# A change to a kernel

A Trainium2 kernel in raw Bass. Each change is traced through the code before it is run; then its result is given, and at the end why.

## The inputs

From the reference program:

~~~python
D_MODEL = 1024
BATCH = 1
SEQ = 512
DEPTH = 2
SSM_GROUP = 16
N_GROUPS = D_MODEL // SSM_GROUP
SSM_STATE = 64
N_HEADS = 16
HEAD_DIM = D_MODEL // N_HEADS
ATTN_DIM = N_HEADS * HEAD_DIM
D_FF = 4 * D_MODEL
Q_BLOCK = 128
N_A_LAYERS = DEPTH // 2
N_B_LAYERS = DEPTH - N_A_LAYERS
RMS_EPS = 1e-6
DT_MIN = 1e-3
DT_MAX = 1e-1
DEPTH_2 = 1
MEM_LEN = 256
DIFF_HEADS = 8
DIFF_HEAD_DIM = 64
DIFF_V_DIM = 2 * DIFF_HEAD_DIM
DIFF_QK_WIDTH = DIFF_HEADS * 2 * DIFF_HEAD_DIM
DIFF_WIDTH = DIFF_HEADS * DIFF_V_DIM
CONV_WIDTH = D_MODEL
CONV_K = 3
MEM_HEADS = 4
MEM_HEAD_DIM = 256
MEM_WIDTH = MEM_HEADS * MEM_HEAD_DIM
N_BRANCH = 3
D_FF_2 = 4 * D_MODEL
NORM_EPS = 1e-6
MASK_VALUE = -1e30
SPLIT_SIZES = (DIFF_QK_WIDTH, DIFF_QK_WIDTH, DIFF_WIDTH, 3 * CONV_WIDTH, MEM_WIDTH, N_BRANCH * D_MODEL)
SPLIT_POINTS = tuple(int(v) for v in np.cumsum(SPLIT_SIZES)[:-1])
PROJ_WIDTH = int(sum(SPLIT_SIZES))
_drawn_inputs = setup_inputs
def setup_inputs(seed=0):
    out = dict(first_inputs(seed))
    for name, value in second_inputs(seed + 1).items():
        if name != "x":
            out[name + "_2"] = value
    return out
def setup_inputs(seed=0):
    import zlib
    import numpy as np
    out = dict(_drawn_inputs(seed))
    spreads = {}
    factors = {'ssm_a_re': 64.0,
     'norm_mem_g_2': 8.0,
     'q_norm_g_2': 6.577,
     'k_norm_g_2': 6.163,
     'lam_k1_2': 2.997,
     'lam_q2_2': 24.141,
     'lam_k2_2': 64.0,
     'subln_g_2': 11.855,
     'mq_norm_g_2': 8.0,
     'mk_norm_g_2': 8.0,
     'norm_mlp_g_2': 3.802}
    for name, (base, spread) in spreads.items():
        noise = np.random.default_rng([zlib.crc32(name.encode()), seed]).standard_normal(out[name].shape)
        drawn = base * np.exp(spread * noise) if base else spread * noise
        out[name] = __import__('jax').numpy.asarray(drawn.astype(out[name].dtype))
    for name, factor in factors.items():
        out[name] = (out[name] * factor).astype(out[name].dtype)
    return out
~~~

## The kernel

This version passes the check below. Parts that the changes do not touch are left out, as marked.

~~~python
import math
from contextlib import ExitStack
import numpy as np
import concourse.bass as bass
from concourse import mybir
F32 = mybir.dt.float32
F32R = mybir.dt.float32r
ACT = mybir.ActivationFunctionType
ALU = mybir.AluOpType
AX = mybir.AxisListType
P = 128
D = 1024
L = 512
KC = D // P
TB = L // P
DFF = 4 * D
QUARTERS = DFF // D
EPS = 1e-6
G = 64
GC = 16
NS = 64
CH = P // GC
NK = L // CH
GB = 8
BATCHES = G // GB
# ... lines 26 to 30 left out
HD = 64
DH = 8
MH = 4
ML = 256
MB = ML // P
STAGES = [("glu", 16)]
for _m in ("mlp1", "mlp2", "mlp3"):
    if _m == "mlp2":
# ... lines 39 to 45 stand in the diff
for _n, _c in STAGES:
# ... lines 47 to 52 stand in the diff
PERS = [D, 256, 128]
# ... lines 54 to 56 left out
        self.at, self.idx, self.it, self.body = at, idx, it, body
    def done(self, d=0):
        n = self.at + d + 1
        return n if self.it is None else self.it * self.body + n
# ... lines 61 to 63 left out
    def chunk(self, per=1):
        n = self.idx // per
        return n if self.it is None else self.it * (self.body // per) + n
# ... lines 67 to 69 left out
    def up(self, sem, by=1):
        self.n[sem] = self.n.get(sem, 0) + by
        return self.now(sem)
    def now(self, sem, d=0):
        n = self.n.get(sem, 0) + d
        return n if self.it is None or not self.per.get(sem) else self.it * self.per[sem] + n
def loop(eng, cnt, times, per):
    before = {s: cnt.n.get(s, 0) for s in per}
# ... lines 78 to 84 left out
def slabs(eng, cnt, name, per, body=4, peel=0):
    first, count = FIRST[name], COUNT[name]
# ... lines 87 to 98 left out
def two_blocks(nc, a):
    ctx = ExitStack()
    base = 16512
    KB = 1024
    def at(name, off, shape, dt=F32):
        return nc.alloc_sbuf_tensor_at(name, [P] + list(shape), dt, offset=base + off)
    R = at("resid", 0, [KC, L])
    raw = at("w_raw", 16 * KB, [RAW, D])
    WH = at("w_hi", 32 * KB, [2, D], F32R)
    WL = at("w_lo", 40 * KB, [2, D], F32R)
    M = at("merged", 48 * KB, [KC, L])
    P1, P2, P3, P4 = (64 + 32 * i for i in range(4))
    XH, XL = at("x_hi", P1 * KB, [KC, L], F32R), at("x_lo", (P1 + 16) * KB, [KC, L], F32R)
    AH, AL = at("a_hi", P2 * KB, [KC, L], F32R), at("a_lo", (P2 + 16) * KB, [KC, L], F32R)
    QH, QL = at("q_hi", P3 * KB, [KC, L], F32R), at("q_lo", (P3 + 16) * KB, [KC, L], F32R)
    KH, KL = at("k_hi", P4 * KB, [KC, L], F32R), at("k_lo", (P4 + 16) * KB, [KC, L], F32R)
# ... lines 115 to 127 left out
    D_PL, D_PH = at("dif_pl", 53 * KB, [NE], F32R), at("dif_ph", 58 * KB, [NE], F32R)
# ... lines 129 to 139 stand in the diff
        so += nbytes
        assert so <= 192 * KB, so
        return at(name, so - nbytes, shape, dt)
    U = ss("ssm_u", G * NK * 4, [G, NK])
    V = ss("ssm_v", G * NK * 4, [G, NK])
    S = ss("ssm_s", G * NK * 4, [G, NK])
    soS = so - G * NK * 4
    Bre, Bim = (at(n, soS + i * G * GC * 4, [G, GC]) for i, n in enumerate(("b_re", "b_im")))
# ... lines 148 to 153 stand in the diff
    KP = ss("ssm_kp", 2 * GB * (2 * CH - 1) * GC * 4, [2, GB, 2 * CH - 1, GC])
# ... lines 155 to 166 left out
    so = 192 * KB
# ... lines 168 to 175 left out
    RB = sm("rms", [L])
    T, T2, SQ, ACC, PSQ = (sm(n, [L]) for n in ("t", "t2", "sq", "acc", "psq"))
    VAL = at("val", (P2 + 28) * KB, [L])
    ident = sm("ident", [P])
    onesd = sm("ones", [P])
    bo64 = sm("ones64", [P])
    bo16 = PSQ[:, 0:P]
    maskr, identr = sm("mask_r", [P], F32R), sm("ident_r", [P], F32R)
    VECT, COLT = sm("vecs", [len(VECS), KC]), sm("cols", [len(COLS)])
    vec = {n: VECT[:, i, :] for i, n in enumerate(VECS)}
    col = {n: COLT[:, i:i + 1] for i, n in enumerate(COLS)}
    lamv = at("lam_v", (P4 + 31) * KB, [4 * HD])
    mx, sums, rs = sm("mx", [2, TB]), sm("sums", [2, TB]), sm("rs", [2, TB])
    lam2, nlam, epsc = sm("lam2", [2]), sm("nlam", [1]), sm("epsc", [len(PERS) + 1])
    vec["final_mix"] = sm("final_mix", [KC])[:]
    MBUF = (T, VAL, at("val2", (P2 + 24) * KB, [L]), at("val3", (P2 + 30) * KB, [L]))
# ... lines 192 to 197 stand in the diff
        for i, n in enumerate(names.split()):
# ... lines 199 to 201 left out
    with ctx:
        LIN = [pb("lin0"), pb("lin1")]
        SCP = ctx.enter_context(nc.psum_tensor("sc", [P, 2 * 512], F32))
        SC = [SCP[:, 0:512], SCP[:, 512:1024], pb("sc2")]
        CS = [SC[0][:, 0:P], SC[2][:, 0:2 * P], SC[0][:, P:L], SC[1][:]]
        BANKS = ((3,), (2, 0), (1,))
        TRP = ctx.enter_context(nc.psum_tensor("tr", [P, 2 * 512], F32))
        TR = [TRP[:, 0:512], TRP[:, 512:1024], pb("tr2")]
        AUX = TR[2]
        MS = [SC[qb // 2][:, qb % 2 * ML:(qb % 2 + 1) * ML] for qb in range(TB)]
        MO = (SC[2], TR[2])
        XTP, YTP = (LIN[i][:].rearrange("p (j g) -> p j g", j=CH) for i in range(2))
        TW = SCP[:].rearrange("p (g j c) -> p g j c", g=GB, j=CH)
# ... lines 215 to 221 stand in the diff
        s_raw = [sem(f"raw_full{i}") for i in range(RAW)]
        s_hi, s_lo = sem("w_hi_done"), sem("w_lo_done")
        s_used, s_evac = sem("slab_used"), sem("slab_evac")
        s_x, s_hid = sem("x_ready"), sem("hid_ready")
        s_t, s_h = sem("t_ready"), sem("h_ready")
        s_step, s_astep, s_pstep = sem("dve_step"), sem("act_step"), sem("pool_step")
        s_in = [sem(f"in{i}") for i in range(7)]
        s_out = sem("out_written")
        s_ss, s_ms, s_v, s_rt = sem("sumsq_ready"), sem("meansq_ready"), sem("var_ready"), sem("root_ready")
        s_sig, s_sq, s_tp = sem("sig_ready"), sem("square_ready"), sem("transposed")
# ... lines 232 to 236 left out
        s_ph, s_pl, s_o, s_oh = sem("probs_hi"), sem("probs_lo"), sem("attn_out"), sem("attn_hi")
        s_tab, s_b0, s_cl, s_wt, s_wtt, s_wi = (sem(n) for n in ("tables_ready", "b0_ready", "cl_ready", "wt_ready", "wt_transposed", "wi_ready"))
        s_k, s_kp, s_vk, s_vr, s_yk = (sem(n) for n in ("kernels_done", "kp_ready", "inflow_done", "inflow_read", "within_done"))
        s_mt = [sem(f"mt_full{i}") for i in range(2)]
        s_u, s_usq, s_usum = (sem(n) for n in ("u_ready", "u_squares", "u_sum"))
        s_pow, s_xt, s_kd = (sem(n) for n in ("powers_ready", "power_tables", "kp_d_added"))
        s_mid, s_state, s_y2, s_z = (sem(n) for n in ("block_states_ready", "states_ready", "y2_done", "z_ready"))
# ... lines 244 to 249 stand in the diff
        block = ctx.enter_context(nc.Block())
# ... lines 251 to 258 left out
        def _(sp):
            def load(slot, slab, full):
# ... lines 261 to 275 stand in the diff
                             a["z"][h * D // ZP:(h + 1) * D // ZP].rearrange("(n p) t -> p n t", p=P)).then_inc(s_zb[h], 16)
            for h in range(ZP):
                sp.wait_ge(s_z, (h + 1) * BATCHES // ZP)
# ... lines 279 to 316 left out
        def _(pe):
# ... lines 318 to 337 left out
            def chunks(n=KC, per=1):
                x0 = c.now(s_x)
                c.up(s_x, n)
                return lambda k: x0 + per * (k + 1)
            def stage(name, xh, xl, cols=L, ready=None, norm=False, mid=None, mid_at=3):
                first = ready is not None
                second = None
                for sl in slabs(pe, c, name, {}, peel=int(first)):
                    if second is not None:
                        linear(sl, xh, xl, cols, second, None, 2)
                    else:
# ... lines 349 to 364 stand in the diff
                    last = nc.tensor.transpose(TRP[:, g * P:(g + 1) * P], WT[:, g, :, :].rearrange("p j c -> p (j c)"), ident[:])
# ... lines 366 to 381 stand in the diff
                if b:
# ... lines 383 to 386 left out
                                            CL[:, at_g, :, :].rearrange("p j c -> p (j c)"), start=True, stop=True)
# ... lines 388 to 393 stand in the diff
                last.then_inc(s_yk, 1)
            pe.wait_ge(s_b0, 2)
            def keep_clock(bank, n):
                for _ in range(n):
                    nc.tensor.matmul(bank[:], ident[:], U[:, 0:GB, :].rearrange("p g k -> p (g k)"), start=True, stop=True)
# ... lines 399 to 406 left out
                last.then_inc(s_y2, 1)
# ... lines 408 to 425 stand in the diff
            keep_clock(WB[7], 1)
# ... lines 427 to 641 left out
            def mixed(name, xh, xl):
                for sl in slabs(pe, c, name, {}, peel=1):
                    if sl.idx % 2 == 0:
                        linear(sl, XH, XL)
                    else:
                        if sl.idx == 1:
# ... lines 648 to 676 stand in the diff
                if h + 1 < MH:
# ... lines 678 to 690 left out
                for j in range(2):
                    cols = slice((2 * h + j) * P, (2 * h + j + 1) * P)
                    for kb in range(MB):
                        nc.tensor.matmul(MO[j][:], MVH[:, kb, cols], M_PH[:, kb, :], start=(kb == 0), stop=False)
# ... lines 695 to 702 stand in the diff
            c = Counts()
            def split_hi(sl):
                if sl.at + 2 >= NSLAB: return
                b, r = (sl.at + 2) % 2, (sl.at + 2) % RAW
                act.wait_ge(s_raw[r], sl.raw_full(2))
                if sl.at >= 0:
                    act.wait_ge(s_used, sl.done())
                nc.scalar.activation(WH[:, b, :], raw[:, r, :], ACT.Copy).then_inc(s_hi, 1)
            def f32(ap):
                return ap.bitcast(F32)
            def hi(dst, src, scale=1.0):
                nc.scalar.activation(dst, src, ACT.Copy, scale=scale).then_inc(s_h, 1)
# ... lines 715 to 719 left out
            def root_and_half_square(y, ms, t, per):
                root(y, ms, per)
                act.wait_ge(s_rt, c.now(s_rt))
# ... lines 723 to 734 stand in the diff
            nc.scalar.activation(SA["er"], SA["zr"], ACT.Exp).then_inc(s_astep, 1)
            act.wait_ge(s_v, c.up(s_v))
            nc.scalar.activation(SA["sin"], SA["th"], ACT.Sin).then_inc(s_astep, 1)
            nc.scalar.activation(SA["cos"], SA["ph"], ACT.Sin).then_inc(s_astep, 1)
# ... lines 739 to 745 stand in the diff
                j = slice(first, first + CH)
                nc.scalar.activation(x[top], LR[top, j, :], ACT.Copy).then_inc(s_xt, 1)
# ... lines 748 to 760 stand in the diff
                    act.wait_ge(s_vk, b - 1)
                for j in range(2):
# ... lines 763 to 773 stand in the diff
                if b >= 2:
                    act.wait_ge(s_mt[b % 2], 16 * CH * (b // 2))
                for j in range(2):
                    nc.scalar.activation(KP[0:GC, b % 2, 4 * j:4 * j + 4, CH - 1:, :].rearrange("p g j c -> p g (j c)"),
# ... lines 778 to 787 stand in the diff
                    nc.scalar.activation(Y[:, b * GB:(b + 1) * GB, :].rearrange("p g k -> p (g k)"), WB[b][:], ACT.Gelu_apprx_tanh).then_inc(s_z, 1)
                act.wait_ge(s_z, (h + 1) * BATCHES // ZP)
# ... lines 790 to 805 left out
            def row(t, n):
                return t[:, bass.ds(n, 1), :].rearrange("p a t -> p (a t)") if not isinstance(n, int) else t[:, n, :]
# ... lines 808 to 814 stand in the diff
                    n = sl.chunk(2)
                    act.wait_ge(s_used, sl.done())
# ... lines 817 to 841 left out
            def keys(name, dst, blocks=TB, behind=None):
                for sl in slabs(act, c, name, {s_tp: 4}, peel=int(behind is not None)):
                    split_hi(sl)
                    if behind is not None and sl.idx == 0:
                        behind()
                    act.wait_ge(s_tp, c.up(s_tp))
                    hi(dst[:, 0:blocks, bass.ds(sl.chunk() * P, P)], TR[0][:, 0:blocks * P].rearrange("p (b d) -> p b d", b=blocks))
# ... lines 849 to 978 left out
            def mixed(name, b):
                for sl in slabs(act, c, name, {s_mg: 2}):
                    split_hi(sl)
                    if sl.idx % 2 == 0:
                        act.wait_ge(s_evac, sl.done())
                        nc.scalar.activation(SQ[:], T[:], ACT.Sigmoid, bias=gain(b, sl.chunk(2))).then_inc(s_sig, 1)
                    else:
                        c.up(s_mg)
# ... lines 987 to 1007 stand in the diff
                for kb in range(MB):
                    nc.scalar.activation(M_PH[:, kb, :], TR[kb][:], ACT.Copy).then_inc(s_ph, 1)
                if h + 1 < MH:
                    mem_exps()
# ... lines 1012 to 1025 stand in the diff
        def _(dve):
            c = Counts()
            TT, STT, TS = nc.vector.tensor_tensor, nc.vector.scalar_tensor_tensor, nc.vector.tensor_scalar
            def after(ins):
                ins.then_inc(s_step, 1)
                dve.wait_ge(s_step, c.up(s_step))
            def f32(ap):
                return ap.bitcast(F32)
            def split_lo(sl):
                if sl.at + 2 >= NSLAB: return
                b, r = (sl.at + 2) % 2, (sl.at + 2) % RAW
                dve.wait_ge(s_hi, sl.done(2))
                TT(WL[:, b, :], raw[:, r, :], f32(WH[:, b, :]), ALU.subtract).then_inc(s_lo, 1)
            def lo(dst, src, h, ready, scale=1.0):
                dve.wait_ge(s_h, c.up(s_h))
                STT(out=dst, in0=src, scalar=scale, in1=f32(h), op0=ALU.mult, op1=ALU.subtract).then_inc(ready, 1)
                c.up(ready)
            def row(t, n):
                return t[:, bass.ds(n, 1), :].rearrange("p a t -> p (a t)") if not isinstance(n, int) else t[:, n, :]
            def gain(name, n):
                v = vec[name]
                return v[:, bass.ds(n, 1)] if not isinstance(n, int) else v[:, n:n + 1]
            def split_read():
                dve.wait_ge(s_x, c.now(s_x))
# ... lines 1050 to 1052 left out
            def refine(y, ms, t, eps):
                after(STT(out=t, in0=y, scalar=-0.5, in1=y, op0=ALU.mult, op1=ALU.mult))
                after(STT(out=t, in0=ms, scalar=eps, in1=t, op0=ALU.add, op1=ALU.mult))
                after(STT(out=y, in0=t, scalar=1.5, in1=y, op0=ALU.add, op1=ALU.mult))
# ... lines 1057 to 1092 left out
            after(TT(A_["s1"], A_["t0"], A_["t1"], ALU.add))
# ... lines 1094 to 1100 stand in the diff
                shape = [P, n, G]
# ... lines 1102 to 1236 left out
            def keys(name, rb, h, l, cols=L, blocks=TB, behind=None):
                for sl in slabs(dve, c, name, {s_h: 4, s_x: 4}, peel=int(behind is not None)):
                    dve.wait_ge(s_used, sl.done())
                    TT((T, T2)[sl.idx % 2][:, 0:cols], LIN[sl.at % 2][:, 0:cols], rb, ALU.mult).then_inc(s_evac, 1)
                    split_lo(sl)
                    if behind is not None and sl.idx == 0:
                        behind()
                    s = bass.ds(sl.chunk() * P, P)
                    lo(l[:, 0:blocks, s], TR[0][:, 0:cols].rearrange("p (b d) -> p b d", b=blocks), h[:, 0:blocks, s], s_x)
# ... lines 1246 to 1468 left out
            def mixed(name, first=False):
                per = {s_sig: 2, s_mg: 2}
                for sl in slabs(dve, c, name, per):
# ... lines 1472 to 1485 left out
                    TT(T2[:], LIN[sl.at % 2][:], SQ[:], ALU.mult).then_inc(s_evac, 1)
                    split_lo(sl)
                    dve.wait_ge(s_evac, sl.done())
# ... lines 1489 to 1500 stand in the diff
                        dve.wait_ge(s_sc, c.up(s_sc))
# ... lines 1502 to 1509 left out
            def mem_probs():
                dve.wait_ge(s_e, c.up(s_e, TB))
# ... lines 1512 to 1518 stand in the diff
                mem_gate(2 * h)
# ... lines 1520 to 1525 left out
# ... lines 1526 to 1532 stand in the diff
                dve.wait_ge(s_used, sl.done())
                dve.wait_ge(s_sig, c.up(s_sig))
                if n:
                    dve.wait_ge(s_mg, c.now(s_mg))
                TT(T2[:], LIN[sl.at % 2][:], MG[n][:], ALU.mult).then_inc(s_evac, 1)
                split_lo(sl)
                dve.wait_ge(s_evac, sl.done())
# ... lines 1540 to 1546 stand in the diff
        @block.gpsimd
        def _(pool):
            c = Counts()
            g_ = nc.gpsimd
            def after(ins):
                ins.then_inc(s_pstep, 1)
                pool.wait_ge(s_pstep, c.up(s_pstep))
# ... lines 1554 to 1575 left out
# ... lines 1576 to 1581 stand in the diff
                    return (t[:, :, b * GB:(b + 1) * GB].rearrange("p j g -> p g j").unsqueeze(3)
# ... lines 1583 to 1630 left out
def kernel(**inputs):
# ... lines 1632 to 1635 left out
    def cols(w):
        return w.reshape(KC, P, -1, P).transpose(2, 1, 0, 3).reshape(-1, P, D)
    def weave(*parts):
        return np.stack(parts, axis=1).reshape(-1, P, D)
    def mlp(w1, w2):
        up, down = cols(w1), [cols(w2[q * D:(q + 1) * D]) for q in range(QUARTERS)]
# ... lines 1642 to 1648 left out
    part = [win[i * KC:(i + 1) * KC] for i in range(10)]
    w = np.concatenate(
        [weave(glu[0:KC], glu[KC:])] + mlp(x["mlp_w1"][0], x["mlp_w2"][0])
# ... lines 1652 to 1658 stand in the diff
# ... lines 1659 to 1661 left out
    vecs = dict(mlp0=x["mlp_norm"][0], mix1=x["mix_norm"][1], kv=x["kv_norm"], mlp1=x["mlp_norm"][1],
                final=x["final_norm"], mix_2=x["norm_mix_g_2"][0], memg=x["norm_mem_g_2"][0],
                mlp_2=x["norm_mlp_g_2"][0], cw0=x["conv_w_2"][0, 0], cw1=x["conv_w_2"][0, 1], cw2=x["conv_w_2"][0, 2],
                bg0=bg[0:D], bg1=bg[D:2 * D], bg2=bg[2 * D:])
# ... lines 1666 to 1669 left out
    mq, mk = x["mq_norm_g_2"][0], x["mk_norm_g_2"][0]
# ... lines 1671 to 1681 left out
    ssm_s = np.concatenate([logdt, twice(x["ssm_a_re"][0]), twice(x["ssm_a_im"][0]), g0, skip], axis=1)
    xs = x["x"][0]
# ... lines 1684 to 1690 stand in the diff
        vecs=np.stack([feat(vecs[n]) for n in VECS], axis=1), cols=np.stack([colsd[n] for n in COLS], axis=1),
        lamv=np.broadcast_to(lamv[None, :], (P, 4 * HD)),
        mem=x["mem_2"][0].T.reshape(KC, P, ML).transpose(1, 0, 2))
# ... lines 1694 to 1699 stand in the diff
    return r.results[0]["out"].transpose(2, 1, 0).reshape(1, L, D)
~~~

## The check

Each version is built for the chip and then run in the instruction-level simulator with its race detector on. The run must end, and the outputs must be finite and agree with the reference within bounds. A version can fail by a data race, a semaphore race, a deadlock, NaN or inf, wrong values, a read of memory that it has not written, or a refusal by the build. The simulator fills memory that was never written with NaN and refuses most reads of bytes that still belong to an earlier tile.

## Change 1, to the kernel above

~~~diff
--- before.py
+++ after.py
@@ -39,7 +39,7 @@
         STAGES += [("fox_f", 1), ("fox_qkv", 24), ("fox_o", 8)]
     if _m == "mlp3":
         STAGES += [("dif_q", 8), ("dif_k", 8), ("dif_v", 8), ("conv", 24), ("dif_o", 16), ("conv_o", 16),
-                   ("mem_k", 8), ("mem_v", 8), ("mem_q", 8), ("mem_g", 8), ("mem_o", 8), ("merge_o", 8)]
+                   ("mem_q", 8), ("mem_g", 8), ("mem_o", 8), ("merge_o", 8)]
     STAGES += [(_m + ".up0", 8), (_m + ".up1", 8), (_m + ".down0", 8), (_m + ".up2", 8), (_m + ".down1", 8),
                (_m + ".up3", 8), (_m + ".down2", 8), (_m + ".down3", 8)]
 FIRST, COUNT, NSLAB = {}, dict(STAGES), 0
@@ -47,6 +47,7 @@
     FIRST[_n] = NSLAB
     NSLAB += _c
 RAW = 4
+MEM_SLABS, MEM_PAIRS, MEM_ROWS = 16, 8, 4
 VECS = ["mlp0", "mix1", "kv", "mlp1", "final", "mix_2", "memg", "mlp_2", "cw0", "cw1", "cw2", "bg0", "bg1", "bg2"]
 COLS = ["bf", "qg", "kg", "sub", "mq0", "mq1", "mk0", "mk1", "sgn"]
 E_OFF = [P * n * (n + 1) // 2 for n in range(TB)]
@@ -129,11 +130,11 @@
     CU, CY = at("conv_u", P4 * KB, [KC, L]), at("conv_y", (P4 + 16) * KB, [KC, L])
     XQ, XQG = at("x_sq", P2 * KB, [KC, L]), at("x_gain_sq", (P2 + 16) * KB, [KC, L])
     MX = at("mem_x", P2 * KB, [KC, ML])
-    MXH, MXL = at("mem_xh", (P2 + 8) * KB, [KC, ML], F32R), at("mem_xl", (P2 + 16) * KB, [KC, ML], F32R)
+    KR, VR = at("mem_k_raw", (P2 + 8) * KB, [KC, ML]), at("mem_v_raw", (P2 + 16) * KB, [MB, D])
     M_E = at("mem_e", (P2 + 8) * KB, [TB, ML])
     M_PH, M_PL = at("mem_ph", (P2 + 16) * KB, [MB, L], F32R), at("mem_pl", (P2 + 20) * KB, [MB, L], F32R)
-    MKH, MKL = at("mk_hi", P4 * KB, [KC, ML], F32R), at("mk_lo", (P4 + 8) * KB, [KC, ML], F32R)
-    MVH, MVL = at("mv_hi", (P4 + 16) * KB, [MB, D], F32R), at("mv_lo", (P4 + 24) * KB, [MB, D], F32R)
+    MKH, MKL = at("mk_hi", P3 * KB, [KC, ML], F32R), at("mk_lo", (P3 + 8) * KB, [KC, ML], F32R)
+    MVH, MVL = at("mv_hi", (P3 + 16) * KB, [MB, D], F32R), at("mv_lo", (P3 + 24) * KB, [MB, D], F32R)
     so = 48 * KB
     def ss(name, nbytes, shape, dt=F32):
         nonlocal so
@@ -148,6 +149,8 @@
     Cre, Cim, B0, DK = (at(n, i * G * GC * 4, [G, GC]) for i, n in enumerate(("c_re", "c_im", "b_0", "d_diag")))
     CL = ss("ssm_cl", G * CH * GC * 4, [G, CH, GC])
     Y = ss("ssm_y", G * NK * 4, [G, NK])
+    USQ = at("ssm_usq", so - 3 * G * NK * 4, [G, NK])
+    ME, MST = at("mem_early", so - 8 * KB, [KC, ML]), at("mem_stage", so - 16 * KB, [MEM_ROWS, 2 * ML])
     WT = at("ssm_wt", 32 * KB, [GB, CH, GC])
     WI = [at("ssm_wi0", 36 * KB, [GB, P]), at("ssm_wi1", 44 * KB, [GB, P])]
     MT = at("ssm_mt", 40 * KB, [2, GB, P])
@@ -192,6 +195,9 @@
     MG = [at(f"mem_gate{i}", (P2 + off) * KB, [L]) for i, off in enumerate((0, 2, 4, 6, 12, 14, 24, 30))]
     MRB = at("mem_rms", (P2 + 26) * KB, [ML])
     MSQ = at("mem_sq", (P2 + 27) * KB, [ML])
+    MT2, KACC = at("mem_t", P2 * KB, [ML]), at("mem_acc", (P2 + 1) * KB, [ML])
+    KSQ = at("mem_k_sq", (P2 + 2) * KB, [2 * ML])
+    KEYR, KEYT = at("key_rms", (P2 + 28) * KB, [MB]), at("key_t", (P2 + 28) * KB + 32, [MB])
     SA = {}
     for tile, names in ((T2, "logdt are aim gain skip dt er zr"), (SQ, "th ph sin cos n den"),
                         (ACC, "t0 t1 wr wi s1 s2 s3 num"), (T, "w_si_r w_si_i skip_g rms_a root")):
@@ -215,7 +221,9 @@
         for i, n in enumerate("fr fi var rms".split()):
             SA[n] = SC[2][:, i * G:(i + 1) * G]
         TBA = SCP[:].rearrange("p (g c) -> p g c", c=GC)
-        IN = (SC[2], TR[2])
+        IN = SC[2]
+        KEYM = TR[1][:, 0:MB * HD].rearrange("p (b c) -> p b c", b=MB)[:, :, 0]
+        MB_OF = [TR[0], TR[1], TR[0], TR[2], TR[2], SC[2], TR[2], SC[1]]
         WB = (LIN[0], LIN[1], TR[0], TR[1], SC[2], TR[2], SC[0], SC[1])
         def sem(name):
             return ctx.enter_context(nc.semaphore(name))
@@ -244,6 +252,12 @@
         s_zd, s_zb = ([sem(f"{n}{i}") for i in range(ZP)] for n in ("z_dram", "zb_full"))
         s_mg = sem("merged_ready")
         s_memin = sem("mem_in")
+        s_cols, s_me, s_mex = sem("cols_in"), sem("mem_early_in"), sem("mem_scaled")
+        s_mw = [sem(f"mem_w{i}") for i in range(RAW)]
+        s_mu, s_mread, s_mst, s_kvr = sem("mem_slab_used"), sem("mem_pair_read"), sem("mem_stored"), sem("mem_kv_raw_in")
+        s_keym, s_keyr, s_krt, s_kt, s_ksq, s_km, s_kroot, s_kn, s_khi, s_vhi, s_mkv = (sem(n) for n in (
+            "key_means", "key_root", "key_rms_ready", "mem_k_scaled", "mem_k_squared", "mem_k_means", "mem_k_root",
+            "mem_k_normed", "mem_k_hi", "mem_v_hi", "mem_kv_ready"))
         s_xq, s_xsum, s_xcomb = sem("x_squared"), sem("x_sums_ready"), sem("x_sums_combined")
         s_gfm, s_rnorm = sem("final_mix_ready"), sem("resid_normed")
         maskf = RB[:, 0:P]
@@ -261,15 +275,38 @@
                 sp.dma_start(raw[:, slot, :], a["w"][bass.ds(slab, 1), :, :].rearrange("a p n -> (a p) n")).then_inc(full, 16)
             sp.wait_ge(s_in[0], 16)
             sp.dma_start(U[:], a["x_a"]).then_inc(s_in[6], 16)
+            sp.dma_start(ME[:], a["mem"]).then_inc(s_me, 16)
             sp.wait_ge(s_in[5], 48)
-            for s in range(RAW):
+            def mem_load(i):
+                if i >= RAW:
+                    sp.wait_ge(s_mu, i - RAW + 1)
+                sp.dma_start(raw[:, i % RAW, :], a["w_mem"][i]).then_inc(s_mw[i % RAW], 16)
+            def mem_store(p):
+                sp.wait_ge(s_mread, p + 1)
+                sp.dma_start(a["kv"][p], MST[:, p % MEM_ROWS, :]).then_inc(s_mst, 16)
+            def weights(s):
+                sp.wait_ge(s_mu, MEM_SLABS - RAW + s + 1)
                 load(s, s, s_raw[s])
+            for i in range(RAW):
+                mem_load(i)
+            for p in range(MEM_PAIRS - 3):
+                for i in range(2):
+                    mem_load(RAW + 2 * p + i)
+                mem_store(p)
             for b in range(BATCHES):
+                if b == 4:
+                    for i in range(2):
+                        mem_load(MEM_SLABS - 2 + i)
+                    mem_store(MEM_PAIRS - 3)
                 sp.wait_ge(s_kd, b + 1)
                 if b >= 2:
                     sp.wait_ge(s_yk, b - 1)
                 for j in range(CH):
                     toeplitz_rows(sp, b, j)
+            for p in range(2):
+                mem_store(MEM_PAIRS - 2 + p)
+                for i in range(2):
+                    weights(2 * p + i)
             def z_load(h):
                 sp.wait_ge(s_zd[h], 16 * CH)
                 sp.dma_start(ZB[:, h * KC // ZP:(h + 1) * KC // ZP, :],
@@ -349,16 +386,44 @@
                         linear(sl, xh, xl, cols, mid if first else None, ready if first else None, mid_at)
                     second = mean_square if first and norm else None
                     first = False
+            mem_at = [0]
+            def memory(n):
+                for i in range(mem_at[0], mem_at[0] + n):
+                    slab, k = divmod(i, KC)
+                    pair, half = divmod(slab, 2)
+                    bank = MB_OF[pair]
+                    if k == 0:
+                        pe.wait_ge(s_mw[slab % RAW], 16 * (slab // RAW + 1))
+                        if half == 0 and bank in MB_OF[:pair]:
+                            pe.wait_ge(s_mread, pair)
+                    if slab < MEM_SLABS // 2:
+                        last = nc.tensor.matmul(bank[:, half * ML:(half + 1) * ML], raw[:, slab % RAW, k * P:(k + 1) * P], ME[:, k, :],
+                                                start=(k == 0), stop=(k == KC - 1))
+                    else:
+                        for j in range(2 * k, 2 * k + 2):
+                            mb, ch = divmod(j, KC)
+                            o = mb * ML + half * P
+                            last = nc.tensor.matmul(bank[:, o:o + P], ME[:, ch, mb * P:(mb + 1) * P], raw[:, slab % RAW, ch * P:(ch + 1) * P],
+                                                    start=(ch == 0), stop=(ch == KC - 1))
+                    if k == KC - 1:
+                        last.then_inc(s_mu, 1)
+                mem_at[0] += n
             pe.wait_ge(s_const, 1)
             for h in range(2):
                 pe.wait_ge(s_usq, h + 1)
                 for b in range(h * BATCHES // 2, (h + 1) * BATCHES // 2):
-                    last = nc.tensor.matmul(AUX[:], bo16, Y[:, b * GB:(b + 1) * GB, :].rearrange("p g k -> p (g k)"),
+                    last = nc.tensor.matmul(AUX[:], bo16, USQ[:, b * GB:(b + 1) * GB, :].rearrange("p g k -> p (g k)"),
                                             start=(b == 0), stop=(b == BATCHES - 1))
             last.then_inc(s_usum, 1)
+            pe.wait_ge(s_mex, KC)
+            memory(48)
+            pe.wait_ge(s_v, 3)
+            memory(16)
             pe.wait_ge(s_u, 1)
             def transposes(b):
                 pe.wait_ge(s_wt, b + 1)
+                if b == 0:
+                    pe.wait_ge(s_mread, 3)
                 if b:
                     pe.wait_ge(s_wi, 2 * b)
                 for g in range(GB):
@@ -366,16 +431,18 @@
                 last.then_inc(s_wtt, 1)
             def inflow(b):
                 pe.wait_ge(s_wi, 2 * (b + 1))
-                if b >= 2:
-                    pe.wait_ge(s_vr, b - 1)
+                if b:
+                    pe.wait_ge(s_vr, b)
                 for g in range(GB):
-                    last = nc.tensor.matmul(IN[b % 2][:, g * NK:(g + 1) * NK], WI[b % 2][:, g, :], U[:, b * GB + g, :],
+                    last = nc.tensor.matmul(IN[:, g * NK:(g + 1) * NK], WI[b % 2][:, g, :], U[:, b * GB + g, :],
                                             start=True, stop=True)
                 last.then_inc(s_vk, 1)
             transposes(0)
             for b in range(1, BATCHES):
                 transposes(b)
+                memory(2)
                 inflow(b - 1)
+            memory(2)
             inflow(BATCHES - 1)
             def kernels(b):
                 pe.wait_ge(s_cl, b + 1)
@@ -388,6 +455,8 @@
                 last.then_inc(s_k, 1)
             def within(b):
                 pe.wait_ge(s_mt[b % 2], 16 * CH * (b // 2 + 1))
+                if WB[b] in MB_OF:
+                    pe.wait_ge(s_mread, max(p for p in range(MEM_PAIRS) if MB_OF[p] is WB[b]) + 1)
                 for g in range(GB):
                     last = nc.tensor.matmul(WB[b][:, g * NK:(g + 1) * NK], MT[:, b % 2, g, :], U[:, b * GB + g, :],
                                             start=(g == 0), stop=False)
@@ -408,18 +477,19 @@
             kernels(0)
             kernels(1)
             pe.wait_ge(s_vr, BATCHES)
-            keep_clock(WB[5], 4)
-            for b in range(BATCHES - 2):
+            memory(8)
+            for b, n in enumerate((4, 4, 5, 5, 6, 0)):
                 kernels(b + 2)
-                if b:
-                    keep_clock(WB[5], 1)
+                memory(n)
                 within(b)
             pe.wait_ge(s_kp, 2 * BATCHES)
+            memory(6)
             pe.wait_ge(s_mid, 1)
-            keep_clock(WB[7], 5)
+            memory(10)
             for b in range(2):
                 outflow(b)
             within(6)
+            pe.wait_ge(s_mread, MEM_PAIRS)
             keep_clock(WB[7], 4)
             for b in range(2, 6):
                 outflow(b)
@@ -648,29 +718,43 @@
                             pe.wait_ge(s_x, c.now(s_x))
                         linear(sl, xh, xl)
             mixed("dif_o", QH, QL)
-            c.up(s_x, KC)
             mean_square(ML)
-            mixed("conv_o", KH, KL)
+            for mb in range(MB):
+                last = nc.tensor.matmul(TR[1][:, mb * HD:(mb + 1) * HD], ACC[:, mb * P:(mb + 1) * P], onesd[:, 0:HD],
+                                        start=(mb == 0), stop=(mb == MB - 1))
+            last.then_inc(s_keym, 1)
+            def key_means():
+                pe.wait_ge(s_ksq, c.up(s_ksq))
+                for j in range(2):
+                    last = nc.tensor.matmul(AUX[:, 0:ML], onesd[:], KSQ[:, j * ML:(j + 1) * ML], start=(j == 0), stop=(j == 1))
+                last.then_inc(s_km, 1)
+            def conv_out():
+                for sl in slabs(pe, c, "conv_o", {s_ksq: 1}):
+                    if sl.idx % 2 == 0:
+                        linear(sl, XH, XL, mid=key_means if sl.idx % 4 == 2 else None)
+                    else:
+                        if sl.idx == 1:
+                            pe.wait_ge(s_x, c.now(s_x))
+                        linear(sl, KH, KL)
+            conv_out()
             def mem_scores(h):
                 for qb in range(TB):
                     q = slice(qb * P, (qb + 1) * P)
                     for j in range(2):
                         ch = 2 * h + j
-                        nc.tensor.matmul(MS[qb], QH[:, ch, q], MKH[:, ch, :], start=(j == 0), stop=False)
-                        nc.tensor.matmul(MS[qb], QH[:, ch, q], MKL[:, ch, :], start=False, stop=False)
-                        last = nc.tensor.matmul(MS[qb], QL[:, ch, q], MKH[:, ch, :], start=False, stop=(j == 1))
+                        nc.tensor.matmul(MS[qb], KH[:, ch, q], MKH[:, ch, :], start=(j == 0), stop=False)
+                        nc.tensor.matmul(MS[qb], KH[:, ch, q], MKL[:, ch, :], start=False, stop=False)
+                        last = nc.tensor.matmul(MS[qb], KL[:, ch, q], MKH[:, ch, :], start=False, stop=(j == 1))
                     if qb % 2:
                         last.then_inc(s_sc, 1)
             def mem_gate(i, mid=None):
                 linear(Slab(FIRST["mem_g"] + i, i, None, 0), XH, XL, mid=mid)
-            tail = head_norm("mem_k", onesd, MXH, MXL, ML, 2)
-            c.up(s_x, KC)
-            tail = to_keys("mem_v", MXH, MXL, ML, MB, first=tail)
             mem_x0 = c.now(s_x)
             def first_mem_scores():
                 pe.wait_ge(s_x, mem_x0 + 2)
+                pe.wait_ge(s_mkv, 4 * MH)
                 mem_scores(0)
-            tail = head_norm("mem_q", onesd, XH, XL, L, 2, first=tail, before_last=first_mem_scores)
+            tail = head_norm("mem_q", onesd, XH, XL, L, 2, before_last=first_mem_scores)
             for h in range(MH):
                 mem_gate(2 * h, tail if h == 0 else None)
                 pe.wait_ge(s_e, c.up(s_e, TB))
@@ -695,8 +779,8 @@
                         nc.tensor.matmul(MO[j][:], MVH[:, kb, cols], M_PL[:, kb, :], start=False, stop=False)
                         last = nc.tensor.matmul(MO[j][:], MVL[:, kb, cols], M_PH[:, kb, :], start=False, stop=(kb == MB - 1))
                     last.then_inc(s_o, 1)
-            stage("mem_o", QH, QL, ready=chunks())
-            stage("merge_o", KH, KL, ready=chunks())
+            stage("mem_o", KH, KL, ready=chunks())
+            stage("merge_o", QH, QL, ready=chunks())
             mlp("mlp3")
         @block.scalar
         def _(act):
@@ -723,12 +807,12 @@
                 nc.scalar.activation(t, y, ACT.Square, scale=0.5 ** 0.5).then_inc(s_rt, 1)
                 c.up(s_rt)
             act.dma_start(T2[:, 0:5 * G], a["ssm_s"]).then_inc(s_in[0], 16)
+            act.dma_start(COLT[:], a["cols"]).then_inc(s_cols, 16)
             for dst, name in ((Bre, "b_re"), (Bim, "b_im"), (GR, "gain_r")):
                 act.dma_start(dst[:], a[name]).then_inc(s_in[5], 16)
+            act.dma_start(VECT[:], a["vecs"]).then_inc(s_in[2], 16)
             for dst, name in ((Cre, "c_re"), (Cim, "c_im")):
                 act.dma_start(dst[:], a[name]).then_inc(s_in[4], 16)
-            act.dma_start(VECT[:], a["vecs"]).then_inc(s_in[2], 16)
-            act.dma_start(COLT[:], a["cols"]).then_inc(s_in[2], 16)
             act.wait_ge(s_in[0], 16)
             nc.scalar.activation(SA["dt"], SA["logdt"], ACT.Exp).then_inc(s_astep, 1)
             act.wait_ge(s_v, c.up(s_v))
@@ -739,7 +823,16 @@
             act.wait_ge(s_in[6], 16)
             for h in range(2):
                 g = slice(h * G // 2, (h + 1) * G // 2)
-                nc.scalar.activation(Y[:, g, :], U[:, g, :], ACT.Square).then_inc(s_usq, 1)
+                nc.scalar.activation(USQ[:, g, :], U[:, g, :], ACT.Square).then_inc(s_usq, 1)
+            act.wait_ge(s_in[2], 16)
+            act.wait_ge(s_me, 16)
+            for k in range(KC):
+                nc.scalar.activation(ME[:, k, :], ME[:, k, :], ACT.Copy, scale=vec["memg"][:, k:k + 1]).then_inc(s_mex, 1)
+            def mem_read(p):
+                act.wait_ge(s_mu, 2 * (p + 1))
+                if p >= MEM_ROWS:
+                    act.wait_ge(s_mst, 16 * (p - MEM_ROWS + 1))
+                nc.scalar.activation(MST[:, p % MEM_ROWS, :], MB_OF[p][:], ACT.Copy).then_inc(s_mread, 1)
             top, bot = slice(0, NS), slice(NS, P)
             act.wait_ge(s_pow, 1)
             for first, x, y in ((0, XT, YT), (1, XTP, YTP)):
@@ -748,13 +841,17 @@
                 nc.scalar.activation(x[bot], LI[bot, j, :], ACT.Copy).then_inc(s_xt, 1)
                 nc.scalar.activation(y[top], LI[top, j, :], ACT.Copy, scale=-1.0).then_inc(s_xt, 1)
                 nc.scalar.activation(y[bot], LR[bot, j, :], ACT.Copy).then_inc(s_xt, 1)
+            mem_read(0)
             root(SA["rms_a"], SA["var"], D, s_v)
             act.wait_ge(s_rt, c.now(s_rt))
             nc.scalar.activation(SA["rms"], SA["rms_a"], ACT.Copy).then_inc(s_rt, 1)
             c.up(s_rt)
+            mem_read(1)
             act.wait_ge(s_tab, 1)
             for half, src in ((slice(0, NS), BBr), (slice(NS, P), BBi)):
                 nc.scalar.activation(B0[half], src[half], ACT.Copy).then_inc(s_b0, 1)
+            mem_read(2)
+            mem_read(3)
             def inflow_weights(b):
                 act.wait_ge(s_wtt, b + 1)
                 if b >= 2:
@@ -763,11 +860,12 @@
                     nc.scalar.activation(WI[b % 2][:, 4 * j:4 * j + 4, :].rearrange("p g n -> p (g n)"), TR[j][:], ACT.Copy).then_inc(s_wi, 1)
             def inflow_read(b):
                 act.wait_ge(s_vk, b + 1)
-                nc.scalar.activation(V[:, b * GB:(b + 1) * GB, :].rearrange("p g k -> p (g k)"), IN[b % 2][:], ACT.Copy).then_inc(s_vr, 1)
+                nc.scalar.activation(V[:, b * GB:(b + 1) * GB, :].rearrange("p g k -> p (g k)"), IN[:], ACT.Copy).then_inc(s_vr, 1)
             inflow_weights(0)
             for b in range(1, BATCHES):
                 inflow_weights(b)
                 inflow_read(b - 1)
+            mem_read(4)
             inflow_read(BATCHES - 1)
             def kernels(b):
                 act.wait_ge(s_k, b + 1)
@@ -778,10 +876,14 @@
                                          SC[j][0:GC, :].rearrange("p (g n) -> p g n", g=4), ACT.Copy).then_inc(s_kp, 1)
             for b in range(BATCHES):
                 kernels(b)
+                if b in (3, 6):
+                    mem_read(5 + b // 6)
             act.wait_ge(s_kd, BATCHES)
             for i in range(2):
                 act.wait_ge(s_mt[i], 16 * CH * BATCHES // 2)
             act.dma_start(R[:], a["x_b"]).then_inc(s_in[1], 16)
+            mem_read(MEM_PAIRS - 1)
+            act.wait_ge(s_mst, 16 * MEM_PAIRS)
             def gelus(h):
                 for b in range(h * BATCHES // ZP, (h + 1) * BATCHES // ZP):
                     act.wait_ge(s_y2, b + 1)
@@ -808,7 +910,6 @@
             def gain(name, n):
                 v = vec[name]
                 return v[:, bass.ds(n, 1)] if not isinstance(n, int) else v[:, n:n + 1]
-            act.wait_ge(s_in[2], 32)
             for sl in slabs(act, c, "glu", {s_t: 2}, peel=1):
                 split_hi(sl)
                 if sl.idx % 2:
@@ -987,21 +1088,44 @@
             act.wait_ge(s_evac, FIRST["conv"] + COUNT["conv"])
             act.wait_ge(s_o, c.now(s_o))
             act.dma_start(MX[:], a["mem"]).then_inc(s_memin, 16)
+            for h in range(MH):
+                act.dma_start(KR[:, 2 * h:2 * h + 2, :].rearrange("p j m -> p (j m)"), a["kv"][h]).then_inc(s_kvr, 16)
+                act.dma_start(VR[:, :, 2 * h * P:2 * (h + 1) * P], a["kv"][MH + h].rearrange("p (b d) -> p b d", b=MB)).then_inc(s_kvr, 16)
             mixed("dif_o", "bg0")
-            act.wait_ge(s_memin, 16)
-            for n in range(KC):
-                hi(MXH[:, n, :], MX[:, n, :], vec["memg"][:, n:n + 1])
             root(MRB[:], AUX[:, 0:ML])
-            mixed("conv_o", "bg1")
-            head_norm("mem_k", MKH, MBUF, ML, 2, 2 * P)
-            keys("mem_v", MVH, MB)
+            act.wait_ge(s_keym, 1)
+            nc.scalar.activation(KEYR[:], KEYM, ACT.Abs_reciprocal_sqrt, bias=epsc[:, 0:1]).then_inc(s_keyr, 1)
+            def heads(t, n):
+                return t[:, bass.ds(n * 2, 2), :].rearrange("p j m -> p (j m)") if not isinstance(n, int) else t[:, 2 * n:2 * n + 2, :].rearrange("p j m -> p (j m)")
+            def conv_out():
+                act.wait_ge(s_krt, 1)
+                for sl in slabs(act, c, "conv_o", {s_kt: 1, s_km: 1, s_kn: 1}):
+                    split_hi(sl)
+                    h = sl.chunk(4)
+                    if sl.idx % 2 == 0:
+                        act.wait_ge(s_evac, sl.done())
+                        nc.scalar.activation(SQ[:], T[:], ACT.Sigmoid, bias=gain("bg1", sl.chunk(2))).then_inc(s_sig, 1)
+                    if sl.idx % 4 == 0:
+                        act.wait_ge(s_kt, c.up(s_kt))
+                        nc.scalar.activation(KSQ[:], heads(KR, h), ACT.Square).then_inc(s_ksq, 1)
+                    if sl.idx % 4 == 1:
+                        for mb in range(MB):
+                            v = bass.ds(h * 2 * P, 2 * P) if not isinstance(h, int) else slice(2 * h * P, 2 * (h + 1) * P)
+                            nc.scalar.activation(MVH[:, mb, v], VR[:, mb, v], ACT.Copy, scale=KEYR[:, mb:mb + 1]).then_inc(s_vhi, 1)
+                    if sl.idx % 4 == 2:
+                        act.wait_ge(s_km, c.up(s_km))
+                        nc.scalar.activation(KACC[:], AUX[:, 0:ML], ACT.Abs_reciprocal_sqrt, bias=epsc[:, 1:2]).then_inc(s_kroot, 1)
+                    if sl.idx % 4 == 3:
+                        act.wait_ge(s_kn, c.up(s_kn))
+                        nc.scalar.activation(heads(MKH, h), heads(KR, h), ACT.Copy).then_inc(s_khi, 1)
+            conv_out()
             def mem_exps():
                 for qb in range(TB):
                     if qb % 2 == 0:
                         act.wait_ge(s_mx, c.up(s_mx))
                     nc.scalar.activation(M_E[:, qb, :], MS[qb], ACT.Exp,
                                          bias=mx[:, 0, qb:qb + 1], accum_out=sums[:, 0, qb:qb + 1]).then_inc(s_e, 1)
-            head_norm("mem_q", QH, MBUF, L, 2, 2 * P, mem_exps)
+            head_norm("mem_q", KH, MBUF, L, 2, 2 * P, mem_exps)
             for h in range(MH):
                 split_hi(Slab(FIRST["mem_g"] + 2 * h, 2 * h, None, 0))
                 act.wait_ge(s_tp, c.up(s_tp))
@@ -1012,14 +1136,14 @@
                 split_hi(Slab(FIRST["mem_g"] + 2 * h + 1, 2 * h + 1, None, 0))
                 for j in range(2):
                     act.wait_ge(s_o, c.up(s_o))
-                    nc.scalar.activation(QH[:, 2 * h + j, :], MO[j][:], ACT.Copy).then_inc(s_oh, 1)
+                    nc.scalar.activation(KH[:, 2 * h + j, :], MO[j][:], ACT.Copy).then_inc(s_oh, 1)
             act.wait_ge(s_evac, FIRST["mem_g"] + COUNT["mem_g"])
             for n in range(KC):
                 nc.scalar.activation(MG[n][:], MG[n][:], ACT.Sigmoid, bias=gain("bg2", n)).then_inc(s_sig, 1)
             for n in range(KC):
                 split_hi(Slab(FIRST["mem_o"] + n, n, None, 0))
                 act.wait_ge(s_mg, c.up(s_mg))
-                hi(KH[:, n, :], M[:, n, :])
+                hi(QH[:, n, :], M[:, n, :])
             residual_hi("merge_o", "mlp_2")
             mlp("mlp3", ())
         @block.vector
@@ -1094,7 +1218,7 @@
             after(TT(A_["t0"], LI[:, 1, :], A_["are"], ALU.mult))
             after(TT(A_["t1"], A_["num"], A_["aim"], ALU.mult))
             after(TT(A_["s2"], A_["t0"], A_["t1"], ALU.subtract))
-            dve.wait_ge(s_in[2], 32)
+            dve.wait_ge(s_cols, 16)
             after(STT(out=A_["fr"], in0=A_["s1"], scalar=col["sgn"], in1=A_["den"], op0=ALU.mult, op1=ALU.mult))
             after(STT(out=A_["fi"], in0=A_["s2"], scalar=col["sgn"], in1=A_["den"], op0=ALU.mult, op1=ALU.mult))
             for n in (1, 2, 4):
@@ -1489,12 +1613,49 @@
                     TT(row(M, n), row(M, n), T2[:], ALU.add).then_inc(s_mg, 1)
                     c.up(s_mg)
             mixed("dif_o", first=True)
-            for n in range(KC):
-                lo(MXL[:, n, :], MX[:, n, :], MXH[:, n, :], s_x, gain("memg", n))
             inv_rms(MRB[:], AUX[:, 0:ML], ML)
-            mixed("conv_o")
-            head_norm("mem_k", MRB[:], ["mk0", "mk1"], MKH, MKL, MBUF, ML, 2, 2 * P)
-            keys("mem_v", MRB[:], MVH, MVL, ML, MB)
+            dve.wait_ge(s_keyr, 1)
+            refine(KEYR[:], KEYM, KEYT[:], EPS)
+            dve.sem_inc(s_krt, 1)
+            dve.wait_ge(s_kvr, 16 * 2 * MH)
+            def heads(t, n):
+                return t[:, bass.ds(n * 2, 2), :] if not isinstance(n, int) else t[:, 2 * n:2 * n + 2, :]
+            def conv_out():
+                for sl in slabs(dve, c, "conv_o", {s_sig: 2, s_mg: 2, s_kroot: 1, s_khi: 1, s_vhi: 2}):
+                    dve.wait_ge(s_used, sl.done())
+                    h, n = sl.chunk(4), sl.chunk(2)
+                    if sl.idx % 2 == 0:
+                        split_read()
+                        TT(T[:], LIN[sl.at % 2][:], RB[:], ALU.mult).then_inc(s_evac, 1)
+                    else:
+                        dve.wait_ge(s_sig, c.up(s_sig))
+                        TT(T2[:], LIN[sl.at % 2][:], SQ[:], ALU.mult).then_inc(s_evac, 1)
+                    split_lo(sl)
+                    if sl.idx % 2:
+                        dve.wait_ge(s_evac, sl.done())
+                        TT(row(M, n), row(M, n), T2[:], ALU.add).then_inc(s_mg, 1)
+                        c.up(s_mg)
+                    if sl.idx % 4 == 0:
+                        TT(heads(KR, h), heads(KR, h), MRB[:].unsqueeze(1).to_broadcast([P, 2, ML]), ALU.mult).then_inc(s_kt, 1)
+                    if sl.idx % 4 == 1:
+                        for mb in range(MB):
+                            v = bass.ds(h * 2 * P, 2 * P) if not isinstance(h, int) else slice(2 * h * P, 2 * (h + 1) * P)
+                            dve.wait_ge(s_vhi, c.up(s_vhi))
+                            STT(out=MVL[:, mb, v], in0=VR[:, mb, v], scalar=KEYR[:, mb:mb + 1], in1=f32(MVH[:, mb, v]),
+                                op0=ALU.mult, op1=ALU.subtract).then_inc(s_mkv, 1)
+                    if sl.idx % 4 == 2:
+                        dve.wait_ge(s_kroot, c.up(s_kroot))
+                        after(STT(out=MT2[:], in0=KACC[:], scalar=0.5, in1=KACC[:], op0=ALU.mult, op1=ALU.mult))
+                        after(STT(out=MT2[:], in0=AUX[:, 0:ML], scalar=EPS * 2 * P / D, in1=MT2[:], op0=ALU.add, op1=ALU.mult))
+                        after(STT(out=KACC[:], in0=MT2[:], scalar=-1.5, in1=KACC[:], op0=ALU.add, op1=ALU.mult))
+                        for j in range(2):
+                            k = KR[:, bass.ds(h * 2 + j, 1), :].rearrange("p a m -> p (a m)") if not isinstance(h, int) else KR[:, 2 * h + j, :]
+                            i = STT(out=k, in0=k, scalar=col[f"mk{j}"], in1=KACC[:], op0=ALU.mult, op1=ALU.mult)
+                        i.then_inc(s_kn, 1)
+                    if sl.idx % 4 == 3:
+                        dve.wait_ge(s_khi, c.up(s_khi))
+                        TT(heads(MKL, h), heads(KR, h), f32(heads(MKH, h)), ALU.subtract).then_inc(s_mkv, 2)
+            conv_out()
             def mem_max():
                 for qb in range(TB):
                     if qb % 2 == 0:
@@ -1512,7 +1673,7 @@
                 after(nc.vector.reciprocal(rs[:, 0, :], sums[:, 0, :]))
                 for qb in range(TB):
                     TS(M_E[:, qb, :], M_E[:, qb, :], rs[:, 0, qb:qb + 1], None, ALU.mult).then_inc(s_p, 1)
-            head_norm("mem_q", RB[:], ["mq0", "mq1"], QH, QL, MBUF, L, 2, 2 * P, mem_max, mem_probs)
+            head_norm("mem_q", RB[:], ["mq0", "mq1"], KH, KL, MBUF, L, 2, 2 * P, mem_max, mem_probs)
             for h in range(MH):
                 if h:
                     mem_probs()
@@ -1526,7 +1687,7 @@
                 mem_gate(2 * h + 1)
                 for j in range(2):
                     dve.wait_ge(s_oh, c.up(s_oh))
-                    TT(QL[:, 2 * h + j, :], MO[j][:], f32(QH[:, 2 * h + j, :]), ALU.subtract).then_inc(s_x, 1)
+                    TT(KL[:, 2 * h + j, :], MO[j][:], f32(KH[:, 2 * h + j, :]), ALU.subtract).then_inc(s_x, 1)
                     c.up(s_x)
             for n in range(KC):
                 sl = Slab(FIRST["mem_o"] + n, n, None, 0)
@@ -1540,7 +1701,7 @@
                 TT(M[:, n, :], M[:, n, :], T2[:], ALU.add).then_inc(s_mg, 1)
                 c.up(s_mg)
                 norm_resid(n)
-                lo(KL[:, n, :], M[:, n, :], KH[:, n, :], s_x)
+                lo(QL[:, n, :], M[:, n, :], QH[:, n, :], s_x)
             dve.wait_ge(s_rnorm, KC)
             residual("merge_o", "mlp_2")
             mlp("mlp3", ())
@@ -1576,6 +1737,7 @@
             pool.sem_inc(s_const, 1)
             after(g_.memset(KP[0:GC, :, :, :, :], 0.0))
             pool.wait_ge(s_in[4], 32)
+            pool.wait_ge(s_usum, 1)
             pool.wait_ge(s_xt, 4)
             for b in range(BATCHES):
                 def tab(t):
@@ -1652,7 +1814,7 @@
         + [cols(forget), weave(cols(x["attn_wq"][0]), cols(kvf[:, 0:D]), cols(kvf[:, D:2 * D])), cols(x["attn_wo"][0])]
         + mlp(x["mlp_w1"][1], x["mlp_w2"][1])
         + [part[0], part[1], part[2], weave(part[3], part[5], part[4]), weave(part[7], cols(x["w_attn_o_2"][0])),
-           weave(part[8], cols(x["w_conv_o_2"][0])), cols(x["w_mem_kv_2"][0]), part[6],
+           weave(part[8], cols(x["w_conv_o_2"][0])), part[6],
            part[9], cols(x["w_mem_o_2"][0]), cols(x["w_o_2"][0])]
         + mlp(x["w_mlp_in_2"][0], x["w_mlp_out_2"][0]))
     assert w.shape[0] == NSLAB
@@ -1684,7 +1846,7 @@
     x_a = xs.reshape(SB, SI, CH, G, GC)[:, :, ::-1].transpose(2, 4, 3, 1, 0).reshape(P, G, NK)
     lamv = np.concatenate([x[n][0] for n in ("lam_q1_2", "lam_k1_2", "lam_q2_2", "lam_k2_2")])
     arrays = dict(
-        w=w, x_a=x_a, x_b=xs.T.reshape(KC, P, L).transpose(1, 0, 2), ssm_s=ssm_s,
+        w=w, w_mem=cols(x["w_mem_kv_2"][0]), x_a=x_a, x_b=xs.T.reshape(KC, P, L).transpose(1, 0, 2), ssm_s=ssm_s,
         gain_r=np.broadcast_to(x["mix_norm"][0].reshape(1, G, GC), (P, G, GC)),
         b_re=twice(x["ssm_b_re"][0]), b_im=twice(x["ssm_b_im"][0]),
         c_re=twice(x["ssm_c_re"][0].transpose(0, 2, 1)), c_im=twice(x["ssm_c_im"][0].transpose(0, 2, 1)),
@@ -1694,6 +1856,7 @@
     arrays = {n: np.ascontiguousarray(v) for n, v in arrays.items()}
     aps = {n: nc.dram_tensor(n, v.shape, F32, kind="ExternalInput").ap() for n, v in arrays.items()}
     aps["z"] = nc.dram_tensor("z_scratch", (D, L), F32, kind="Internal").ap()
+    aps["kv"] = nc.dram_tensor("kv_scratch", (MEM_PAIRS, P, 2 * ML), F32, kind="Internal").ap()
     aps["out"] = nc.dram_tensor("out", (P, KC, L), F32, kind="ExternalOutput").ap()
     two_blocks(nc, aps)
     r = run_bass_kernel_spmd(nc, [arrays], core_ids=[0])
~~~

### Trace

**Step 1. Hunks in order.**
- STAGES: `mem_k`, `mem_v` dropped (16 slabs).
- Constants `MEM_SLABS, MEM_PAIRS, MEM_ROWS = 16, 8, 4`.
- SBUF: `KR`, `VR` replace `MXH`, `MXL`; `MKH`..`MVL` move from P4 to P3; new `USQ`, `ME`, `MST`, `MT2`, `KACC`, `KSQ`, `KEYR`, `KEYT`.
- PSUM: `IN` becomes `SC[2]` alone; `MB_OF` maps eight pairs onto TR0, TR1, TR0, TR2, TR2, SC2, TR2, SC1.
- New semaphores, including the single `s_mst`.
- SP: `mem_load`, `mem_store`, later weight loads.
- PE: `memory(n)`, changed inflow and clock fillers, key means, `conv_out`.
- ACT and DVE: `mem_read`, gain scaling, interleaved key and value work, Q/K swap. Pool: wait on `s_usum`.
- Host: `w_mem`, DRAM `kv`, weight order.

**Step 2. SSM-phase addresses.** G*NK*4 = 64*64*4 = 16 KB. U is 48-64, V 64-80, S 80-96, CL 96-128, Y 128-144, so `so` is 144 KB. USQ is 96-112, inside CL. ME is 136-144 and MST 128-136, both inside Y. MST is 4*512*4 = 8 KB, an exact fit. Pool's table loop now follows `pool.wait_ge(s_usum, 1)`, so PE has read USQ before that loop. Y is written by `gelus`, behind `act.wait_ge(s_mst, 16 * MEM_PAIRS)` and `mem_read(7)`, whose `s_mu` 16 covers every PE read of ME. Both overlays close there.

**Step 3. Slab count.** `memory` calls: 48+16 = 64; 7*2+2 = 16, total 80; 8+4+4+5+5+6+0 = 32, total 112; 6+10 = 16, total 128 = 16 slabs of 8. No remainder.

**Step 4. Does PSUM reuse hold?** Pair 2 (TR0) waits `s_mread` 2, after pairs 0 and 1. Pair 3 (TR2 = AUX) follows `pe.wait_ge(s_v, 3)`; ACT's waits for er and for sin and cos are 1 and 2, and the root of `var` is 3. Pair 4 waits `s_mread` 4. Pair 5 (SC2) starts at index 80 after `s_vr` 8. Pair 6 starts at 96 with `s_mread` 6. Pair 7 (SC1) starts at 112 after `s_kp` 16, so the last kernel read precedes it. `transposes(0)` waits 3. `within(2)`, `(3)`, `(4)`, `(5)` and `(7)` wait 3, 2, 6, 7 and 8. Inflow's single bank is held by `s_vr >= b`. The banks close.

**Step 5. Can SP, PE and ACT block each other?** Slabs 0-3 load at once. At p=0, slabs 4 and 5 need `s_mu` 1 and 2, and store 0 needs `s_mread` 1. ACT's `mem_read(0)` needs `s_mu` 2. PE reaches slab 4 and waits `s_mread` 2; `mem_read(1)` needs only `s_mu` 4 and var. At p=4, loads 12 and 13 need `s_mu` 9 and 10, supplied by the pieces before `inflow(7)`; `mem_read(4)` stands before `inflow_read(7)`, and `inflow(7)` needs only seven inflow reads. At SP's b=4, loads 14 and 15 need `s_mu` 11 and 12, which PE gives by its b=1; store 5 needs `mem_read(5)`, after ACT's `kernels(3)`, which needs only batch 1's Toeplitz rows. `mem_read(6)` follows `kernels(6)`, needing batch 4's rows, which follow store 5. No cycle in the printed lines.

**Step 6. Slab semaphores.** `s_mw[i % RAW]` is per slot, and the reload waits `s_mu`, raised by PE after the slot's previous wait. At most one load per `s_mw` is outstanding. Closed.

**Step 7. Does `s_mst` identify the store it waits for?** Every store increments one semaphore: `sp.dma_start(a["kv"][p], MST[:, p % MEM_ROWS, :]).then_inc(s_mst, 16)`. A store is gated only by `sp.wait_ge(s_mread, p + 1)`. ACT performs `mem_read(0)` to `mem_read(3)` with no `s_mst` wait, since `p >= MEM_ROWS` is false. So several of the stores can be in flight at once. Intervening loads wait on `s_mu`, never on a store's completion.

ACT then runs `mem_read(4)`, which waits `s_mst >= 16` and overwrites row 0, the source of store 0. Unless another line orders store 0 first, other stores' increments can meet that 16: store 1's whole sixteen, or a mix of engine completions. The Trainium skill's "DMA: Bandwidth & Descriptors" states that completion is not FIFO per issuing engine, and that two DMAs in flight sharing one semaphore can satisfy an intermediate threshold before the intended one has landed. The same SP queue therefore does not order these increments.

**Step 8. Does another line order store 0 before `mem_read(4)`?** ACT also waits `s_mu >= 10`. Slabs 8 and 9 were loaded by `mem_load(8)` and `mem_load(9)` at p=2, after stores 0 and 1 were issued. `mem_read(5)` waits 32 and `mem_read(6)` waits 48 with the same shape. Only the last wait, 16*8 = 128, is a full total. Whether those loads finishing also covers the earlier stores is not settled here; if it does not, this is an ambiguous wait, with a write-after-read hazard on MST behind it.

**Step 9. Other semaphore totals.** `s_kvr` is waited at 16*2*MH = 128, all eight loads; `s_in[2]` now covers VECT alone at 16; `s_cols` is separate. `s_mkv` gets two from MVL and two from MKL per head, 16 = 4*MH. These close.

**Step 10. Second block.** PE raises `s_keym` after dif_o's matmuls, and KEYR comes after it, so MVH and MKH at P3 replace QH/QL after their readers. `key_means` reuses AUX after `s_ksq`, itself after DVE's `s_kt`, which follows `inv_rms`. The fourth tag writes MKL after `s_khi`. The printed `-1.5` yields a negated root; whether the key gains or the queries cancel that sign rests in lines left out. KR and VR load earlier than MXH was written; the P2 users before that point are also partly left out.

**Step 11. Operands.** The raw and ME matmul operands are both F32, outputs are 256 or 128 columns inside a bank, and the DMAs touch only SBUF and DRAM. `KEYM` is read by ACT and DVE, both legal on PSUM.

**Step 12. Weighing.** An `s_mst` fault would be met early, at `mem_read(4)`. A detector that orders completions on one queue would miss it; one reporting memory first would name MST as a data race. The sign and early P2 loads are unproven. The forecast is a semaphore race.

Verdict before the run: it fails with a semaphore race (chance of passing: 33 in 100).

### Result

The version failed with a data race.

~~~text
RaceCondition: Single-core race (core 0)
READ(mem_t_163) without proper synchronization with prior op WRITE(mem_t_163) which is DVE instruction #1558, but this READ is only synchronized with DVE instructions through #1556.
Prior Instruction I-16908 : DVE TensorScalarPtr wait:S[mem_k_root]>=R[DVE_tmp_16905] out=[dt.float32@mem_t_163_set:[[256, 128], [1, 256]]] in=[dt.float32@mem_acc_164_set:[[256, 128], [1, 256]], 0.5, dt.float32@mem_acc_164_set:[[256, 128], [1, 256]]] op0=AluOpType.mult reverse0=False op1=AluOpType.mult reverse1=False apply_transpose=False is_tensor_scalar_addr=False is_scalar_tensor_tensor=True is_tensor_tensor_scan=False negate_second_output=False  update:S[dve_step]++1
Current Instruction I-16910 : DVE TensorScalarPtr wait:S[dve_step]>=383 out=[dt.float32@mem_t_163_set:[[256, 128], [1, 256]]] in=[dt.float32@tr2_set:[[512, 128], [1, 256]], 0.00000025, dt.float32@mem_t_163_set:[[256, 128], [1, 256]]] op0=AluOpType.add reverse0=False op1=AluOpType.mult reverse1=False apply_transpose=False is_tensor_scalar_addr=False is_scalar_tensor_tensor=True is_tensor_tensor_scan=False negate_second_output=False  update:S[dve_step]++1
~~~

## Trying a fix

The message pairs two DVE operations on `mem_t`: I-16908 writes `MT2`, and I-16910 reads it behind `dve_step>=383`. The `mem_k_root` wait takes its count from a register, but 383 is a constant. DVE's `conv_out` calls `after` three times per four-slab body, while its dictionary `{s_sig: 2, s_mg: 2, s_kroot: 1, s_khi: 1, s_vhi: 2}` omits `s_step`. `now` therefore adds no `it * per`; after the first pass the old total already meets the wait. The count must advance by 3 per body, which the dictionary supplies. The same kind of lost count stands on ACT: the old `mixed` did `c.up(s_mg)` on odd slabs, and the new `conv_out` does not. DVE still raises `s_mg` eight times there, so ACT's `mem_o` waits before reading `M` are 8 short. `c.up(s_mg, KC)` restores them.

~~~diff
--- before.py
+++ after.py
@@ -1120,4 +1120,5 @@
                         nc.scalar.activation(heads(MKH, h), heads(KR, h), ACT.Copy).then_inc(s_khi, 1)
             conv_out()
+            c.up(s_mg, KC)
             def mem_exps():
                 for qb in range(TB):
@@ -1622,5 +1623,5 @@
                 return t[:, bass.ds(n * 2, 2), :] if not isinstance(n, int) else t[:, 2 * n:2 * n + 2, :]
             def conv_out():
-                for sl in slabs(dve, c, "conv_o", {s_sig: 2, s_mg: 2, s_kroot: 1, s_khi: 1, s_vhi: 2}):
+                for sl in slabs(dve, c, "conv_o", {s_sig: 2, s_mg: 2, s_kroot: 1, s_khi: 1, s_vhi: 2, s_step: 3}):
                     dve.wait_ge(s_used, sl.done())
                     h, n = sl.chunk(4), sl.chunk(2)
~~~

Each pass now waits for its own three steps, and the total after four passes grows by 12, which later `after` calls need. ACT's `s_mg` waits start past conv_o's eight increments. No new wait depends on a later event. The shared `s_mst` of step 7 stays, since the run got beyond its waits. The risks left are the sign of the keys and left-out `s_x` counts on PE; a pass is somewhat likelier than not. Chance of passing: 77 in 100.

The patched version passed the check.

The data race no longer appears and the build passes; the patched version was not run on a chip. The `s_step` entry cures the fault by restoring the moving target, with no overlap given up. `c.up(s_mg, KC)` was not tested alone, so it is not proven; it follows from the counts. That later `after` calls need a total grown by 12 rests on left-out lines of `loop`.

## Why change 1 failed

The rule is the code's `now`: in a rolled loop, a target taken from it moves from trip to trip only for semaphores in the per-trip table. Before the change, the key normalisation ran in `head_norm`, likely with its steps counted; the printed part of `mixed` calls no `after`.

A chip is exposed too: the Trainium skill's "VectorE: DVE Perf Modes" says the DRAIN does not make a same-engine read-after-write safe. Its measured cases are a `[P,1]` scalar and a tile's tail, not this full-width read.

The trace in hindsight. Step 9 checked some totals and ended "These close", and step 10 went through `conv_out` without comparing each engine's counts with the increments behind its own waits, in the loop and after it. That comparison, read beside the printed `now`, shows both slips: the missing `s_step` on DVE and the dropped `c.up(s_mg)` on ACT.

Steps 7, 8 and 12 took `s_mst` for the checker's finding. The run got past `mem_read(4)` without reporting it, and the patched version keeps those lines. The pass alone does not settle the partial waits 16, 32, 48 and 64 on a chip. Step 8 left out the last of them: `mem_read(7)` waits `16 * (7 - 4 + 1)` = 64. The forecast of a semaphore race does not stand.

To carry over. When work moves into a rolled loop whose wait targets come from a per-trip table, take on each engine every semaphore whose counted total sets one of its waits, in the loop or after it, waits inside helpers such as `after` included. Count that semaphore's increments per trip, whichever engine raises it, and compare with the table or, where only waits outside the rolled loop rest on the total, with an advance made in bulk outside it, like `c.up(s_mg, KC)`. A semaphore that the engine raises but never waits on by such a count needs no entry. When a loop is rewritten, also check that counts it only advanced, like ACT's `c.up(s_mg)`, are kept.
